# A change to a kernel

A Trainium2 kernel in Tile. Each change is traced through the code before it is run; then its result is given, and at the end why.

## The inputs

From the reference program:

~~~python
D_MODEL = 1024
BATCH = 1
SEQ = 2048
DEPTH = 1
DEC_BATCH = 8
DEC_SEQ = 16
PAST_LEN = 512
CHUNK = 64
HEAD_DIM = 64
N_FOX = 6
N_RWKV = 6
N_MEM = 4
W_FOX = N_FOX * HEAD_DIM
W_RWKV = N_RWKV * HEAD_DIM
W_MEM = N_MEM * HEAD_DIM
D_MIX = W_FOX + W_RWKV + W_MEM
N_MEM_TOK = 256
LORA_W = 32
LORA_A = 32
Q_BLOCK = 128
NORM_EPS = 1e-6
GN_EPS = 64e-5
FOX_COLS = 4 * W_FOX + N_FOX
RWKV_COLS = 4 * W_RWKV + LORA_W + LORA_A
MEM_COLS = 2 * W_MEM
N_IN = FOX_COLS + RWKV_COLS + MEM_COLS
kernel_name = "fox_rwkv7_memxattn_streaming_step"
_drawn_inputs = setup_inputs
def setup_inputs(seed: int = 0) -> dict:
    key = jax.random.key(seed)
    ks = iter(jax.random.split(key, 48))
    def nrm(shape, s=1.0):
        return s * jax.random.normal(next(ks), shape, jnp.float32)
    def gain(shape):
        return 1.0 + 0.05 * nrm(shape)
    return {
        "x_prompt": nrm((BATCH, SEQ, D_MODEL)),
        "x_sample": nrm((DEC_BATCH, DEC_SEQ, D_MODEL)),
        "mem_prompt": nrm((BATCH, N_MEM_TOK, D_MODEL)),
        "cache_fox_k": nrm((DEPTH, DEC_BATCH, PAST_LEN, N_FOX, HEAD_DIM)),
        "cache_fox_v": nrm((DEPTH, DEC_BATCH, PAST_LEN, N_FOX, HEAD_DIM)),
        "cache_fox_logf": jax.nn.log_sigmoid(2.0 + nrm((DEPTH, DEC_BATCH, PAST_LEN, N_FOX))),
        "cache_mem_k": nrm((DEPTH, DEC_BATCH, N_MEM_TOK, N_MEM, HEAD_DIM)),
        "cache_mem_v": nrm((DEPTH, DEC_BATCH, N_MEM_TOK, N_MEM, HEAD_DIM)),
        "state_rwkv": nrm((DEPTH, DEC_BATCH, N_RWKV, HEAD_DIM, HEAD_DIM), 0.3),
        "state_rwkv_shift": nrm((DEPTH, DEC_BATCH, 1, RWKV_COLS)),
        "norm_g": gain((DEPTH, D_MODEL)),
        "w_in": nrm((DEPTH, D_MODEL, N_IN), D_MODEL ** -0.5),
        "fox_q_g": gain((DEPTH, HEAD_DIM)),
        "fox_k_g": gain((DEPTH, HEAD_DIM)),
        "fox_b_f": 2.0 + 0.1 * nrm((DEPTH, N_FOX)),
        "rwkv_mu": jax.random.uniform(next(ks), (DEPTH, RWKV_COLS), jnp.float32, 0.1, 0.9),
        "rwkv_w0": -0.5 + 0.5 * nrm((DEPTH, W_RWKV)),
        "rwkv_w_up": nrm((DEPTH, LORA_W, W_RWKV), 0.3 * LORA_W ** -0.5),
        "rwkv_a0": 0.1 * nrm((DEPTH, W_RWKV)),
        "rwkv_a_up": nrm((DEPTH, LORA_A, W_RWKV), 0.5 * LORA_A ** -0.5),
        "rwkv_k_k": 0.85 + 0.05 * nrm((DEPTH, W_RWKV)),
        "rwkv_k_a": gain((DEPTH, W_RWKV)),
        "rwkv_r_k": 0.1 * nrm((DEPTH, W_RWKV)),
        "rwkv_gn_w": gain((DEPTH, W_RWKV)),
        "rwkv_gn_b": 0.01 * nrm((DEPTH, W_RWKV)),
        "mem_norm_g": gain((DEPTH, D_MODEL)),
        "w_mem_kv": nrm((DEPTH, D_MODEL, 2 * W_MEM), D_MODEL ** -0.5),
        "mem_q_g": gain((DEPTH, HEAD_DIM)),
        "mem_k_g": gain((DEPTH, HEAD_DIM)),
        "w_out": nrm((DEPTH, D_MIX, D_MODEL), D_MIX ** -0.5),
    }
def setup_inputs(seed=0):
    import zlib
    import numpy as np
    out = dict(_drawn_inputs(seed))
    spreads = {}
    factors = {'cache_fox_logf': 3.513,
     'fox_q_g': 21.475,
     'rwkv_k_k': 89.248,
     'rwkv_gn_w': 4.286,
     'rwkv_gn_b': 34.599,
     'mem_q_g': 21.369}
    for name, (base, spread) in spreads.items():
        noise = np.random.default_rng([zlib.crc32(name.encode()), seed]).standard_normal(out[name].shape)
        drawn = base * np.exp(spread * noise) if base else spread * noise
        out[name] = __import__('jax').numpy.asarray(drawn.astype(out[name].dtype))
    for name, factor in factors.items():
        out[name] = (out[name] * factor).astype(out[name].dtype)
    return out
~~~

## The kernel

This version passes the check below. Parts that the changes do not touch are left out, as marked.

~~~python
import collections
import math
from contextlib import ExitStack
import concourse.bass as bass
import concourse.tile as tile
from concourse import mybir
from concourse._compat import with_exitstack
F32 = mybir.dt.float32
F32R = mybir.dt.float32r
BF16 = mybir.dt.bfloat16
AF = mybir.ActivationFunctionType
ALU = mybir.AluOpType
AX = mybir.AxisListType
D = 1024
KC = 8
XKB = 8
# ... lines 17 to 30 left out
NT = 2176
NTT = 17
FQ, FK, FV, FG = 0, 384, 768, 1158
RW = 1542
LORA = RW + 1152
RG = RW + 1216
MQ, MG = 3142, 3398
# ... lines 38 to 41 left out
V_G, V_MG, V_MU, V_W0, V_A0, V_KK, V_KA, V_RK, V_GNW, V_GNB = 0, 8, 16, 29, 32, 35, 38, 41, 44, 47
NV = 50
@with_exitstack
def kernel_body(ctx: ExitStack, tc: tile.TileContext, I: dict, O: dict):
    nc = tc.nc
    V, S, G, PE, SY = nc.vector, nc.scalar, nc.gpsimd, nc.tensor, nc.sync
    VG = G if VGP else V
    def mm(out, lhsT, rhs, start=True, stop=True):
        PE.matmul(out, lhsT, rhs, start=start, stop=stop, skip_group_check=True)
    def tt(e, out, a, b, op):
        e.tensor_tensor(out=out, in0=a, in1=b, op=op)
    def stt(out, a, s, b, op0, op1):
        V.scalar_tensor_tensor(out=out, in0=a, scalar=s, in1=b, op0=op0, op1=op1)
    def ts(e, out, a, s1, s2, op0, op1):
        e.tensor_scalar(out=out, in0=a, scalar1=s1, scalar2=s2, op0=op0, op1=op1)
    def bc(ap, shape):
        while len(ap.shape) < len(shape):
            ap = ap.unsqueeze(len(ap.shape))
        return ap.to_broadcast(shape)
    M, A_, SUB, MAX = ALU.mult, ALU.add, ALU.subtract, ALU.max
# ... lines 62 to 69 left out
    fg_d = dt("fg_d", [384, NT])
    mg_d = dt("mg_d", [256, NT])
# ... lines 72 to 76 left out
    ident = ct("ident", [128, 128])
    SY.dma_start(ident, I["ident"])
    vec = ct("vec", [128, NV])
    SY.dma_start(vec, I["vec"])
    gains = ct("gains", [128, 2, 64])
    bf_b = ct("bf_b", [128, 6])
    SY.dma_start(bf_b, I["fox_b_f"].partition_broadcast(128))
# ... lines 84 to 86 left out
    fl = ct("fl", [128, NTT, 6])
    ncn_c = ct("ncn", [128, 6])
    nck = ct("nck", [128, 6, 16])
    off = ct("off", [128, 16, 6])
# ... lines 91 to 96 left out
    def rsqrt_small(out, ssum, n, scale, eps):
        ts(V, out, ssum, scale, eps, M, A_)
        tt(G, out, out, mhalf[:, :n], ALU.pow)
    with ExitStack() as p1:
        c1 = pools(p1, "c1")
        rv = pools(p1, "rv")
        sm = pools(p1, "sm", bufs=2)
        ce = pools(p1, "ce")
        rw = pools(p1, "rw")
        xs_ = pools(p1, "xs")
# ... lines 107 to 115 left out
        ts(V, omu, vec[:, V_MU:V_MU + 13], -1.0, 1.0, M, A_)
        vh = c1t("vh", [128, 24])
        HW0, HA0, NKK, HKK, HKA, OHKA, GW5, GB5 = 0, 3, 6, 9, 12, 15, 18, 21
        for dst, src, s1, s2 in ((HW0, V_W0, 0.5, 0.0), (HA0, V_A0, 0.5, 0.0), (NKK, V_KK, -1.0, 0.0),
                                 (HKK, V_KK, 0.5, 0.0), (HKA, V_KA, 0.5, 0.0), (OHKA, V_KA, -0.5, 1.0),
                                 (GW5, V_GNW, 0.5, 0.0), (GB5, V_GNB, 0.5, 0.0)):
            ts(V, vh[:, dst:dst + 3], vec[:, src:src + 3], s1, s2, M, A_)
        WUP = c1t("WUP", [96, 2, 384], F32R, ce)
        shp = c1t("shp", [128, 13, 8])
        SY.dma_start(shp, I["shiftT"])
# ... lines 126 to 143 left out
        pj = pools(p1, "pj", bufs=3, space=bass.MemoryType.PSUM)
# ... lines 145 to 147 left out
        def wd_load(*parts, src="w_in"):
            where, n = [], 0
            for c0, w in parts:
                if where and where[-1][0] + where[-1][1] == c0:
                    where[-1][1] += w
                else:
                    where.append([c0, w, n])
                n += w
            key = (src, *parts)
            kept = split.get(key)
            if kept is None and src == "w_in":
                split[key] = dt(f"w{len(split)}_d", [256, 8 * n])
            hl = [[], []]
            for j, k0 in enumerate(range(0, KC, 4)):
                both = ws.tile([128, 2, 4, 256], F32R, tag="hl", name="w")
                flat = both.rearrange("p a k c -> p (a k c)")[:, :8 * n]
                hi, lo = (flat[:, 4 * n * a:4 * n * (a + 1)].rearrange("p (k c) -> p k c", c=n) for a in range(2))
                if kept is not None:
                    SY.dma_start(flat.bitcast(F32), kept[128 * j:128 * j + 128])
                else:
                    raw = ws.tile([128, 4, 256], F32, tag="w", name="wraw", bufs=WRAW)[:, :, :n]
                    for c0, w, o in where:
                        SY.dma_start(raw[:, :, o:o + w], I[src][128 * k0:128 * (k0 + 4), c0:c0 + w].rearrange("(k p) c -> p k c", p=128))
                    S.copy(hi, raw)
                    tt(G, lo, raw, hi.bitcast(F32), SUB)
                    if key in split:
                        SY.dma_start(split[key][128 * j:128 * j + 128], flat.bitcast(F32))
                hl[0].append(hi)
                hl[1].append(lo)
            return hl
        def proj_d(hl, c, m, xk, off, n):
            out = pj.tile([128, 512], F32, tag="pj", name="pjd")
            for k in range(KC):
                for a, b in ((0, 0), (0, 1), (1, 0)):
                    mm(out[:m, :n], hl[a][k // 4][:, k % 4, c:c + m], xk[k][:, b, off:off + n],
                       start=(k == 0 and a + b == 0), stop=(k == KC - 1 and a == 1))
            return out
        def spans(tok0, off, n):
            a = min(max(512 - off, 0), n)
            return [(o, m, t) for o, m, t in ((0, a, tok0 + off), (a, n - a, TP)) if m]
        def prep_x(tok0, n, xtok, xT, gcol, tiles=None, between=lambda: None):
            nt = n // 128
            first = n == 640
            ssq = sm.tile([128, 2, 8], F32, tag="ssq", name="ssq")
            rsq = sm.tile([128, 8], F32, tag="rsq", name="rsq")
            rb = xs_.tile([128, 512], F32, tag="rb", name="rb")
            rb4 = sm.tile([128, 512], F32, tag="nsq", name="rb4", bufs=1) if first else None
            xk, raws = [], []
            for t0, t1 in ((0, 2), (2, 5)) if first else ((0, nt),):
                c0, c1 = 128 * t0, 128 * t1
                if first:
                    m = c1 - c0
                    sqs = [rv.tile([128, 8, 256], F32, tag="gm", name="xsq", bufs=2)] if not t0 else [
                        rv.tile([128, 5, 384], F32, tag="gm", name="xsq", bufs=2), rv.tile([128, 3, 384], F32, tag="su", name="xsq2")]
                    pq = ps.tile([128, 512], F32, tag="ra", name="pq")
                    if not t0:
                        threes = [ws.tile([128, 2, 4, 256], F32, tag="hl", name="xraw").rearrange("p x a b -> p (x a b)")[
# ... lines 205 to 207 left out
                    for j, k in enumerate((0, 3, 6, 7)):
                        for a, w, r0 in spans(tok0, c0, m):
                            SY.dma_start(threes[j][:, :, c0 + a:c0 + a + w],
                                         xT[128 * k:128 * (k + threes[j].shape[1]), r0:r0 + w].rearrange("(k p) t -> p k t", p=128))
                    for k in range(KC):
                        sq = sqs[k // 5 if t0 else 0][:, k % 5 if t0 else k, :]
                        S.activation(sq, raws[k][:, c0:c1], AF.Square)
                        if k:
                            tt(V, sqs[0][:, 0, :], sqs[0][:, 0, :], sq, A_)
                    for t in range(t1 - t0):
                        mm(pq[:, t:t + 1], sqs[0][:, 0, 128 * t:128 * t + 128], one1, start=t == 0)
                    rsqrt_small(rsq[:, t0:t1], pq[:, 0:t1 - t0], t1 - t0, 1.0 / D, EPS)
                else:
                    for t in range(t0, t1):
                        r0 = tok0 + 128 * t
                        for j in range(2):
                            xt = xs_.tile([128, 512], F32, tag="xraw", name="xt", bufs=3)
                            SY.dma_start(xt, xtok[r0:r0 + 128, 512 * j:512 * j + 512])
                            S.activation(xt, xt, AF.Square, accum_out=ssq[:, j, t:t + 1])
                    tt(V, ssq[:, 0, :nt], ssq[:, 0, :nt], ssq[:, 1, :nt], A_)
                    rsqrt_small(rsq[:, t0:t1], ssq[:, 0, t0:t1], t1 - t0, 1.0 / D, EPS)
                pb = (ps if first else pj).tile([128, 512], F32, tag="ra" if first else "pj", name="pb")
                for t in range(t0, t1):
                    mm(pb[:, 128 * t - c0:128 * t - c0 + 128], rsq[:, t:t + 1].to_broadcast([128, 128]), ident)
# ... lines 232 to 234 left out
                for k in range(KC):
                    if not t0:
                        xk.append(tiles[k] if tiles else xs_.tile([128, 2, 640], F32R, tag="xk", name="xk", bufs=XKB))
                        if not first:
                            raws.append(xs_.tile([128, 512], F32, tag="xraw", name="xraw", bufs=3))
                            SY.dma_start(raws[k][:, :n], xT[128 * k:128 * (k + 1), tok0:tok0 + n])
                    raw, hl = raws[k], xk[k]
                    for r_, o, a, b in cuts:
                        stt(raw[:, a:b], raw[:, a:b], vec[:, gcol + k:gcol + k + 1], r_[:, a - o:b - o], M, M)
                    S.copy(hl[:, 0, c0:c1], raw[:, c0:c1])
                    tt(G if k % 2 else V, hl[:, 1, c0:c1], raw[:, c0:c1], hl[:, 0, c0:c1].bitcast(F32), SUB)
# ... lines 246 to 261 stand in the diff
                if it == 3:
                    S.copy(sho[:m, ci, 8:9], out[:m, npr - 1:npr])
                if off + n > 512:
                    sp = out[:m, npr:n].rearrange("p (s t) -> p s t", t=16)
                    S.copy(sho[:m, ci, 0:8], sp[:, :, 15])
                    xss = (rv if key in "gv" else rw).tile([128, 128], F32, tag="xssk" if key == "l" else "xss" + key, name="xss" + key, bufs=3)
                    x3 = xss[:m, :].rearrange("p (s t) -> p s t", t=16)
                    S.activation(x3[:, :, 1:16], sp[:, :, 0:15], AF.Identity, scale=mu)
                    G.tensor_copy(x3[:, :, 0], shp[:m, ci, :])
                    stt(x3, sp, om, x3, M, A_)
# ... lines 272 to 290 stand in the diff
                for j in range(2):
                    tmp = rw.tile([32, 512], F32, tag=("e1", "e3")[j], name="ltmp")[:, :n]
                    S.activation(tmp, src[32 * j:32 * j + 32, :n], AF.Identity if j else AF.Tanh)
                    hi = LW[0:32, j, off:off + n]
                    V.tensor_copy(hi, tmp)
                    V.tensor_copy(LW[64:96, j, off:off + n], hi.bitcast(F32))
                    tt(V, LW[32:64, j, off:off + n], tmp, hi.bitcast(F32), SUB)
        state = {"n": 0}
        quarters = [(0, 0), (1, 1), (0, 1), (1, 0)]
        def at(h, a=0):
            return slice(64 * (h ^ a), 64 * (h ^ a) + 64)
        def per_head(sq, nt):
# ... lines 303 to 307 left out
            r = sm.tile([128, 8], F32, tag="inv", name="inv")[:, :2 * nt]
            V.tensor_copy(r, pss[:, :2 * nt])
            return r
        def spread(out, r, nt):
            n = 2 * nt
            pt = ps.tile([128, 512], F32, tag="ra", name="spt")
            PE.transpose(pt[0:n, 0:128], r, ident)
            rr = sm.tile([8, 128], F32, tag="spr", name="spr", bufs=1)[:n]
# ... lines 316 to 320 left out
        def rwkv_in(p, k, r, v, g, sample, tok0):
# ... lines 322 to 346 left out
            stt(gt, e5, 1.0, g, A_, M)
            ts(V, e1, e1, 0.5, 0.5, M, A_)
            V.tensor_tensor_scan(e2, reset[:, 512:640] if sample else reset[:, 0:512], e1, 0.0, M, A_)
# ... lines 350 to 353 left out
            wc = sm.tile([128, 8], F32, tag="wc", name="wc")
# ... lines 355 to 359 left out
            ts(G, e5, e3, col(HKA), col(OHKA), M, A_)
            tt(G, e5, k, e5, M)
            stt(e3, e3, 1.0, iw, A_, M)
# ... lines 363 to 368 left out
            for c0 in range(0, nch, 4):
# ... lines 370 to 374 left out
                for h in range(2):
                    tt(V, gm[:, h, c0:c0 + cn, :], gp[h][:, :cn, :],
                       maskG[:, 1 if sample else 0, :].unsqueeze(1).to_broadcast([128, cn, 128]), M)
# ... lines 378 to 397 left out
            for t in range(1, 15):
                w = tmp[:nl, :t * (15 - t)].rearrange("p (a b) -> p a b", b=15 - t)
                tt(V, w, bc(yt[:, 0:t, t:t + 1], [nl, t, 15 - t]),
                   yt[:, t:t + 1, t + 1:].to_broadcast([nl, t, 15 - t]), M)
                tt(V, yt[:, 0:t, t + 1:], yt[:, 0:t, t + 1:], w, A_)
# ... lines 403 to 407 left out
            return p, sample, n, nch, tok0, ar, xtb, xd, gm, wc, gt, bv, bk, v
        def rwkv_mid(p, sample, n, nch, tok0, ar, xtb, xd, gm, wc, gt, bv, bk, v):
# ... lines 410 to 413 left out
            else:
# ... lines 415 to 427 left out
                stt(xd[:, :, 16:32], gp[:, 8:16, 16:32], first16, xd[:, :, 16:32], M, A_)
# ... lines 429 to 455 left out
            if sample:
                sS, um_so = (two[:, j].rearrange("p (c h s v) -> p c h s v", c=2, h=2, s=4) for j in range(2))
                uv = rv.tile([128, 2, 2, 64], F32, tag="x1", name="sU")
                for h in range(2):
                    for c in range(2):
                        SY.dma_start(sS[64 * h:64 * h + 64, c, h, :, :],
                                     I["stateT"][4 * c:4 * c + 4, 2 * p + h].rearrange("s k v -> k s v"))
# ... lines 463 to 465 left out
            turn = lambda to, src, h: mm(to, src, ident[at(h), at(h)])
# ... lines 467 to 469 left out
            for c in range(nch):
                for h in range(2):
                    turn(pv[at(h, 1), c, :], v[at(h), 64 * c:64 * c + 64], h)
                    if not sample:
                        turn(pa[at(h), c, :], ar[at(h), 0, 64 * c:64 * c + 64], h)
            for h in range(2):
                S.copy(uv[at(h, 1), h], pv[at(h, 1), :nch])
                if sample:
                    S.copy(sS[at(h, 1), :, h], uv[at(h, 1), h].unsqueeze(2).to_broadcast([64, 2, 4, 64]))
# ... lines 479 to 486 left out
            for c in range(nch):
                for h, a in quarters:
                    turn(pt[h][at(h, a), c, :], bk[at(h), c, a, :], h)
            for h in range(2):
                S.copy(bt[:, h, :nch], pt[h][:, :nch])
            if sample:
                return p, sample, n, nch, tok0, ar, xtb, gm, bt, wc, gt, bv, (sS, uv, um_so)
            return p, sample, n, nch, tok0, ar, xtb, gm, bt, wc, gt, bv, (uv, zr)
        def rwkv_scan(p, sample, n, nch, tok0, ar, xtb, gm, bt, wc, gt, bv, su):
            ch3 = lambda ap: ap.rearrange("p (c t) -> p c t", t=64)
            if sample:
# ... lines 498 to 500 left out
                m4 = seqm.unsqueeze(2).to_broadcast([128, 4, 64])
                for c in range(nch):
# ... lines 503 to 506 left out
                    pb = sm.tile([128, 64], F32, tag="pb", name="pb_")
                    w = sm.tile([128, 4, 64], F32, tag="w4", name="w4", bufs=1)
                    tt(V, w, pp_.rearrange("p (s v) -> p s v", v=64), m4, M)
                    V.tensor_reduce(out=pb, in_=w.rearrange("p s v -> p v s"), op=A_, axis=AX.X)
# ... lines 511 to 515 left out
                    for h in range(2):
                        tt(V, um[:, h], uv[:, h, c, :].unsqueeze(1).to_broadcast([128, 4, 64]), m4, M)
                    for h in range(2):
                        mm(pS[at(h)], bt[:, h, c, :], um[:, h])
                    for h in range(2):
                        rr = at(h)
                        w = sm.tile([128, 4, 64], F32, tag="w4", name="w4b", bufs=1)
                        tt(V, w[rr], sS[rr, c, h, :, :], bc(wc[rr, 4 * c:4 * c + 4], [64, 4, 64]), M)
                        tt(V, so[rr, c], w[rr], pS[rr].rearrange("p (s v) -> p s v", v=64), A_)
# ... lines 525 to 530 left out
                return p, sample, n, nch, tok0, gt, bv, py, so
# ... lines 532 to 542 left out
            for a in range(2):
# ... lines 544 to 547 left out
                if a:
                    tt(V, ya, pz, ch3(ar[:, 1, :n]), A_)
# ... lines 550 to 562 left out
            for c in range(8):
# ... lines 564 to 566 left out
                stt(dst, cur, wc[:, c:c + 1], pS[:, c, :], M, A_)
# ... lines 568 to 572 left out
            return p, sample, n, nch, tok0, gt, bv, py, None
        def rwkv_out(p, sample, n, nch, tok0, gt, bv, py, so):
# ... lines 575 to 584 left out
            spread(sq, r, nt)
            stt(ysb, ysb, vh[:, GW5 + p:GW5 + p + 1], sq, M, M)
            stt(bv, bv, vh[:, GB5 + p:GB5 + p + 1], ysb, A_, A_)
            tt(V, bv, bv, gt, M)
            SY.dma_start(o_d[384 + 128 * p:384 + 128 * (p + 1), tok0:tok0 + n], bv)
            if sample:
                for c in range(2):
                    pt = pg.tile([128, 512], F32, tag="gr", bufs=2, name="pst")
                    for s in range(4):
                        PE.transpose(pt[0:64, 128 * s:128 * s + 128], so[:, c, s, :], ident)
                    sst = rv.tile([64, 4, 2, 64], F32, tag="gm", name="sst", bufs=2)
# ... lines 596 to 608 stand in the diff
        def targets(what, t, nt):
            if what in "KV":
                return [rows(x, t, nt) for x in ((mk_d, O["mk_p"]) if what == "K" else (mv_d, O["mv_p"]))]
            r = [rows({"q": q_d, "k": k_d, "v": v_d, "m": mq_d}[what], t, nt)]
            if what in "kv":
                r.append(rows(O[f"f{what}_s"], 0, 1) if t == 16 else rows(O[f"f{what}_p"], t, nt))
            return r
        def normed(o_, whats):
            nt, nh = o_.shape[1], o_.shape[2]
            sq = sm.tile([128, 8, 64], F32, tag="nsq", name="nsq", bufs=1)[:, :nt * nh]
            s4 = sq.rearrange("p (t h) d -> p t h d", h=nh)
            S.activation(s4, o_, AF.Square)
            r_ = sm.tile([128, 8], F32, tag="nr", name="nr")[:, :nt * nh]
            V.tensor_reduce(out=r_, in_=sq, op=A_, axis=AX.X)
# ... lines 623 to 627 left out
            for j, w in enumerate(whats):
                tt(G, o_[:, :, n * j:n * j + n], s4[:, :, n * j:n * j + n],
                   GAIN[w].unsqueeze(1).unsqueeze(1).to_broadcast([128, nt, n, 64]), M)
        def put(out, parts, t0):
            nt, n = out.shape[1], len(parts)
            o_ = sm.tile([128, 512], F32, tag="qk", name="qk")[:, :128 * nt * n].rearrange("p (t c) -> p t c", t=nt)
            h4 = lambda ap: ap.rearrange("p t (h d) -> p t h d", d=64)
            whats = [w for w, _ in parts]
            S.copy(o_, out)
            n = sum(GAIN[w] is not None for w in whats)
            if n:
                normed(h4(o_[:, :, :128 * n]), whats[:n])
            spans_ = [(0, 2, parts[0])] if len(parts) == 2 and parts[1] == (whats[0], parts[0][1] + 128) else [
                (j, 1, x) for j, x in enumerate(parts)]
            for j, m, (w, c) in spans_:
                for dst in targets(w, t0, nt):
                    SY.dma_start(dst[:, :, c:c + 128 * m], o_[:, :, 128 * j:128 * (j + m)])
# ... lines 645 to 652 stand in the diff
                for t in range(m):
# ... lines 654 to 674 stand in the diff
                th = sm.tile([128, 512], F32, tag="gth", name="gth")[:, :nb]
                S.activation(th, out[:, :nb], AF.Tanh, scale=0.5)
                stt(th, th, 1.0, out[:, :nb], A_, M)
# ... lines 678 to 690 stand in the diff
                SY.dma_start(dst[:, 1, :], I[b].partition_broadcast(128))
            ts(V, qg8, qg8, 0.125, None, M, ALU.bypass)
            mg, mG = (x.rearrange("p a b -> p (a b)") for x in (maskG, I["maskG"]))
            for dst, src in ((bones, I["bones"]), (mg, mG), (reset[:, 0:512], I["reset"][:, 0:512]),
                             (reset[:, 512:640], I["reset"][:, 512:640])):
                raw = xs_.tile([128, 512], F32, tag="xraw", name="craw", bufs=3)[:, :src.shape[1]]
                SY.dma_start(raw, src)
                S.copy(dst, raw)
            stt(centre, bones.bitcast(F32), -1.0 / 64, ident, M, A_)
            SY.dma_start(seqm, I["seqm"])
            SY.dma_start(first16, I["first16"])
            for j, n in enumerate(("w_up", "a_up")):
                raw = xs_.tile([128, 512], F32, tag="xraw", name="uraw", bufs=3)[0:32, 0:384]
                SY.dma_start(raw, I[n])
                S.copy(WUP[0:32, j, :], raw)
                S.copy(WUP[32:64, j, :], WUP[0:32, j, :].bitcast(F32))
                tt(V, WUP[64:96, j, :], raw, WUP[0:32, j, :].bitcast(F32), SUB)
        def forget():
            tri = sm.tile([128, 2, 128], F32, tag="nsq", name="tri", bufs=1)
            SY.dma_start(tri, I["tri"])
            tl = sm.tile([128, 512], F32, tag="gth", name="forget")
            lf, *w = (tl[:, 102 * j:102 * j + 102] for j in range(4))
            flf = fl.rearrange("p t h -> p (t h)")
# ... lines 714 to 716 left out
            ts(V, w[1], w[0], 1.0, 2.0, M, A_)
# ... lines 718 to 721 left out
            for d_ in (15, 13, 11, 9, 7, 5, 3):
                stt(w[2], w[2], 1.0 / d_, w[1], A_, M)
            stt(w[2], w[2], 1.0, w[0], A_, M)
            V.tensor_scalar_min(lf, flf, 0.0)
            stt(lf, w[2], -2.0, lf, M, A_)
# ... lines 727 to 731 left out
            mm(pc[:, 96:192], one1.to_broadcast([128, 128]), lf[:, 0:96])
# ... lines 733 to 735 left out
            V.memset(off[:, 0, :], 0.0)
            for t in range(1, 16):
                tt(V, off[:, t, :], off[:, t - 1, :], tot[:, t - 1, :], A_)
            tt(V, nck.rearrange("p h t -> p t h"), pc[:, 0:96].rearrange("p (t h) -> p t h", h=6), off, A_)
# ... lines 740 to 742 left out
            PE.transpose(pn[0:96, 0:128], nck.rearrange("p h t -> p (h t)"), ident)
            nr = sm.tile([96, 2, 128], F32R, tag="w4", name="nr", bufs=1)
            S.copy(nr[:, 0], pn[0:96, 0:128])
            tt(V, nr[:, 1], pn[0:96, 0:128], nr[:, 0].bitcast(F32), SUB)
            on = sm.tile([96, 128], F32, tag="nsq", name="on", bufs=1)
# ... lines 748 to 751 left out
        def memory_x():
# ... lines 753 to 755 left out
            memx.extend(prep_x(0, 256, I["mem"], I["memT"], V_MG, tiles))
        def last_columns():
            V.memset(sho[64:128, 12, :], 0.0)
            for c0 in range(0, 13, 4):
                cn = min(4, 13 - c0)
                pt = ps.tile([128, 512], F32, tag="ra", name="psh")
                for c in range(cn):
                    PE.transpose(pt[0:9, 128 * c:128 * c + 128], sho[:, c0 + c, :], ident)
                shr = sm.tile([128, 512], F32, tag="gth", name="shr")[0:9]
                S.copy(shr[:, :128 * cn], pt[0:9, :128 * cn])
                for a, m, to in (((0, 512, 512 * (c0 // 4)),), ((0, 512, 512),), ((0, 128, 1024), (128, 384, 1216)),
                                 ((0, 64, 1152),))[c0 // 4]:
                    for src, rr in ((O["rh_s"], slice(0, 8)), (O["rh_p"], slice(8, 9))):
                        SY.dma_start(src[:, to:to + m], shr[rr, a:a + m])
        waiting, scanned, scols = [], [], []
        def finish():
            if waiting:
                scanned.append(rwkv_scan(*rwkv_mid(*waiting.pop())))
        def output():
            while scanned:
                rwkv_out(*scanned.pop())
        for it in range(4):
            samp = it == 0
# ... lines 779 to 803 stand in the diff
                if (it, p) in SAMP:
                    output()
                    finish()
                    q = SAMP.index((it, p))
                    waiting.append(rwkv_in(q, *scols[q], True, TP))
                if (it, p) == (3, 2):
                    last_columns()
                mine = others[CUT[it][p]:CUT[it][p + 1]]
                for j, f in enumerate(mine):
                    if j == min(OUT, len(mine) - 1):
                        output()
                    if it == 3 and p == 2:
                        if j == FIN:
                            finish()
                        if j == MX:
                            memory_x()
                        if j >= len(mine) - 2:
# ... lines 821 to 827 stand in the diff
        for p in range(3):
            PE.transpose(pt[0:64, 128 * p:128 * p + 128], ST[:, p, :], ident)
        sst = rv.tile([64, 6, 64], F32, tag="gm", name="sstp", bufs=2)
        S.copy(sst, pt[0:64, 0:384].rearrange("p (h k) -> p h k", k=64))
        SY.dma_start(O["rs_p"].rearrange("h v k -> v h k"), sst)
    with ExitStack() as p2:
        lt = pools(p2, "lt", bufs=2)
        c2 = pools(p2, "c2")
        def c2t(name, shape, dtype=F32):
            return c2.tile(shape, dtype, tag=name, name=name)
        wk = pools(p2, "wk", bufs=2)
        k0 = pools(p2, "k0", bufs=2)
# ... lines 840 to 847 left out
        SY.dma_start(negm, I["negm"])
        NB = c2t("NB", [128, 4, 6, 16])
        for qb in range(4):
            tt(V, NB[:, qb], nck, bc(off[:, 4 * qb, :], [128, 6, 16]), A_)
# ... lines 852 to 855 left out
        S.copy(idr, ident)
# ... lines 857 to 862 left out
        SY.dma_start(cl, I["clf"])
        one48 = lt.tile([48, 512], F32, tag="ob", name="one48")
        V.memset(one48, 1.0)
        V.tensor_tensor_scan(cl, one48, cl, 0.0, M, A_)
# ... lines 867 to 872 left out
        def split_keys(k1, k2, src, n):
            src = src[:, :n]
            S.copy(k1[0:64, :n], src)
            S.copy(k2[0:64, :n], src)
            tt(V, k2[64:128, :n], src, k1[0:64, :n].bitcast(F32), SUB)
            G.memset(k1[64:128, :n].bitcast(F32), 0.0)
        def turned_in(src, n):
            t_ = c2.tile([128, 4, 128], F32, tag="tok", name="tok", bufs=3)[:, :n // 128]
            SY.dma_start(t_, src.rearrange("(t p) c -> p t c", p=128))
            pt = qa.tile([128, 512], F32, tag="pt", bufs=PTB, name="pt")
            for t in range(n // 128):
                PE.transpose(pt[:, 128 * t:128 * t + 128], t_[:, t, :], ident)
# ... lines 885 to 911 left out
        def mem_keys(U, hp):
            cs = slice(128 * hp, 128 * hp + 128)
            def step():
# ... lines 915 to 923 left out
            return [step]
        def queries(U, q, qsrc, qb, hp, fox):
# ... lines 926 to 928 left out
            def load():
# ... lines 930 to 937 left out
                for h in range(2):
                    src = pt[64 * h:64 * h + 64]
                    S.copy(q["Q1"][h][0:64], src)
                    S.copy(q["Q2"][h][64:128], src)
                    tt(V, q["Q2"][h][0:64], src, q["Q1"][h][0:64].bitcast(F32), SUB)
                    G.memset(q["Q1"][h][64:128].bitcast(F32), 1.0)
                q["mx"] = wk.tile([128, 2, 4, qb + 1 if fox else 1], F32, tag="mx" + s_, name="mx", bufs=1 + fox)
            def fox_max(h, t, c0, nk):
                n = min(512, nk - c0)
                pm = (qb_.tile([128, 512], F32, tag="pm", name="pm", bufs=PMB) if hp or qb else
                      qa.tile([128, 512], F32, tag="pt", bufs=PTB, name="pm"))
                mm(pm[:, :n], q["Q1"][h][:, 128 * t:128 * t + 128], U["K1"][c0 // 512][h][:, :n])
                to = q["mx"][:, h, t, c0 // 512:c0 // 512 + 1]
                if c0 + n == nk:
                    V.tensor_tensor_reduce(out=pm[:, :n], in0=pm[:, :n], in1=mneg[:, 512 - n:], scale=1.0,
                                           scalar=-3.0e38, op0=A_, op1=MAX, accum_out=to)
# ... lines 954 to 962 left out
            def negate():
# ... lines 964 to 968 left out
                for h in range(2):
                    if fox:
                        ts(V, q["mr"][:, :, 32 * h], mx[:, h], off[:, 4 * qb, 2 * hp + h:2 * hp + h + 1], -1.0, A_, M)
# ... lines 972 to 974 left out
                pr = qa.tile([128, 512], F32, tag="pt", bufs=PTB, name="pr")
# ... lines 976 to 988 left out
        def attend(U, q, qb, hp, fox, gsrc, dst):
# ... lines 990 to 993 left out
            def scores(kt, h):
# ... lines 995 to 999 left out
                if fox and kt >= 4 * qb:
                    tt(V, pS[:, c0:c0 + 128], pS[:, c0:c0 + 128], negm[:, 2, :], A_)
# ... lines 1002 to 1008 left out
            def values(kt, h):
# ... lines 1010 to 1012 left out
                Ph, Pl = P.pop((kt, h))
# ... lines 1014 to 1017 left out
                if kt == last - 1:
# ... lines 1019 to 1030 left out
                    else:
                        if not h:
                            R["pd"] = qa.tile([128, 512], F32, tag="pt", bufs=PTB, name="pd")
                        mm(R["pd"][64 * h:64 * h + 64], one1[64 - 64 * h:65 - 64 * h].to_broadcast([1, 64]), rs)
            def step(i):
# ... lines 1036 to 1062 left out
            return [lambda i=i: step(i) for i in range(len(seq) + LAG)], [ending] if dst is None else [sums, out]
        def sample(fox, hp):
            nk = 512 if fox else 256
            qsrc, ckT, cv, gsrc = (q_d, I["cfkT"], I["cfv"], fg_d) if fox else (mq_d, I["cmkT"], I["cmv"], mg_d)
# ... lines 1067 to 1069 left out
            def load():
# ... lines 1071 to 1083 left out
                pt = qa.tile([128, 512], F32, tag="pt", bufs=PTB, name="pt3")
                for j in range(1 + fox):
                    PE.transpose(pt[:, 128 * j:128 * j + 128], qt[:, j, :], ident)
                R["qk"] = m[:, 512:768].rearrange("p (a b) -> p a b", b=128)
                S.copy(R["qk"][:, 0:1 + fox, :], pt[:, 0:128 + 128 * fox].rearrange("p (a b) -> p a b", b=128))
            def masked(h):
                rr = slice(64 * h, 64 * h + 64)
                D = R["D", h] = big("sD")
# ... lines 1092 to 1103 left out
            def soft(h):
# ... lines 1105 to 1108 left out
                sb = R["sb"] = R["D", h][:, 640:1280]
                st = wk.tile([128, 4], F32, tag="st3", name="st3")
                if fox:
                    V.tensor_tensor_reduce(out=sb[:, 0:512], in0=pS, in1=R["nbp"][:, h, :], scale=1.0, scalar=-3.0e38,
                                           op0=A_, op1=MAX, accum_out=st[:, 0:1])
                    pN = qb_.tile([128, 512], F32, tag="pm", name="pN3", bufs=PMB)
                    dg = R["D", h][:, 1920:2048]
                    ts(V, dg, ident, ncn_c[:, hh:hh + 1], None, M, ALU.bypass)
                    mm(pN[:, 0:128], R["qk"][rr, 0, :], R["qk"][rr, 1, :], stop=False)
                    mm(pN[:, 0:128], one1.to_broadcast([128, 128]), dg, start=False)
                    V.tensor_tensor_reduce(out=sb[:, 512:640], in0=pN[:, 0:128], in1=negm[:, 1, :], scale=1.0,
                                           scalar=st[:, 0:1], op0=A_, op1=MAX, accum_out=st[:, 1:2])
                    src = sb
                else:
                    V.tensor_reduce(out=st[:, 1:2], in_=pS[:, :nk], op=MAX, axis=AX.X)
                    src = pS[:, :nk]
                ts(V, st[:, 2:3], st[:, 1:2], -1.0, None, M, ALU.bypass)
                S.activation(sb[:, :nall], src, AF.Exp, bias=st[:, 2:3], accum_out=st[:, 3:4])
                V.reciprocal(st[:, 3:4], st[:, 3:4])
                ts(V, sb[:, :nall], sb[:, :nall], st[:, 3:4], None, M, ALU.bypass)
            def turn(h):
                PT = R["PT", h] = R["D", h][:, 1280:1920].rearrange("p (a b) -> p a b", b=128)
                for g0 in range(0, nall // 128, 4):
                    gn = min(4, nall // 128 - g0)
                    pt = qa.tile([128, 512], F32, tag="pt", bufs=PTB, name="pt3b")
                    for t in range(gn):
                        PE.transpose(pt[:, 128 * t:128 * t + 128], R["sb"][:, 128 * (g0 + t):128 * (g0 + t) + 128], ident)
                    S.copy(PT[:, g0:g0 + gn, :], pt[:, :128 * gn].rearrange("p (a b) -> p a b", b=128))
            def values():
                po = qa.tile([128, 512], F32, tag="pt", bufs=PTB, name="po3")
# ... lines 1139 to 1148 left out
            def out():
                r0 = 128 * hp + (0 if fox else 768)
                SY.dma_start(o_d[r0:r0 + 128, TP:NT], R["gt"])
            r = [load]
            for h in range(2):
                r += [lambda f=f, h=h: f(h) for f in (masked, soft, turn)]
            return r + [values, out]
        def unit(U, hp, qb, fox):
            cs, qs = slice(128 * hp, 128 * hp + 128), slice(512 * qb, 512 * qb + 512)
            r0 = 128 * hp + (0 if fox else 768)
            dst = None if fox and (hp, qb) == (2, 3) else o_d[r0:r0 + 128, qs]
            q = {}
            return (queries(U, q, (q_d if fox else mq_d)[qs, cs], qb, hp, fox),
                    *attend(U, q, qb, hp, fox, (fg_d if fox else mg_d)[cs, qs], dst))
        def out_weights(ks):
            W = {}
            def load(k):
                raw = lp.tile([128, D], F32, tag="xo", name="wr")
                SY.dma_start(raw, I["w_out"][128 * k:128 * k + 128, :])
# ... lines 1168 to 1171 left out
        def project(W, ks, t, xsrc, dst):
            n = len(ks)
            ts_ = slice(128 * t, 128 * t + 128)
            def load():
                ot = lt.tile([128, 5, 128], F32, tag="ot", name="ot", bufs=1)[:, :n]
                for a, k in enumerate(ks):
                    if a == 0 or k != ks[a - 1] + 1:
                        m = next((b for b in range(a + 1, n) if ks[b] != ks[b - 1] + 1), n) - a
                        SY.dma_start(ot[:, a:a + m], o_d[128 * k:128 * (k + m), ts_].rearrange("(k p) t -> p k t", p=128))
                W["x", t] = xt = lp.tile([128, D], F32, tag="xo", name="xo")
                SY.dma_start(xt, xsrc[ts_, :])
# ... lines 1183 to 1185 left out
            def half(j):
                xt, oh = W["x", t], W["o", t]
                js = slice(512 * j, 512 * j + 512)
                py = qa.tile([128, 512], F32, tag="pt", bufs=PTB, name="py")
# ... lines 1190 to 1193 left out
                tt(V, xt[:, js], py, xt[:, js], A_)
# ... lines 1195 to 1197 left out
        def project_last(W, held):
            ys, ohs = {}, {}
            def load(j):
                y = big("y2").rearrange("p (t c) -> p t c", t=2)
                r0 = 1536 + 256 * j
                SY.dma_start(y, y_d[r0:r0 + 256].rearrange("(t p) c -> p t c", p=128))
                ys[j] = y
            def rows_in(t):
                ot = lt.tile([128, 5, 128], F32, tag="ot", name="ot", bufs=1)[:, 0:2]
                ts_ = slice(1536 + 128 * t, 1664 + 128 * t)
                SY.dma_start(ot, o_d[0:256, ts_].rearrange("(k p) t -> p k t", p=128))
# ... lines 1209 to 1211 left out
            def split():
                ohs["held"] = hl = lt.tile([128, 2, 5, 128], F32R, tag="oh", name="oh")[:, :, 0:4]
                src = held["ob"].rearrange("p (t c) -> p t c", t=4)
# ... lines 1215 to 1219 left out
                py = qa.tile([128, 512], F32, tag="pt", bufs=PTB, name="py")
# ... lines 1221 to 1262 left out
        at, mix = 0, []
# ... lines 1264 to 1286 left out
        mix.sort(key=lambda x: x[:3])
# ... lines 1288 to 1293 left out
_TICK = 10240 / 3
# ... lines 1295 to 1317 left out
def _columns(off, dims, memo={}):
    key = (off, tuple(map(tuple, dims)))
    if key not in memo:
        at = [off]
# ... lines 1322 to 1329 left out
def _touched(i):
    r = []
    for w, aps in ((0, i.ins), (1, i.outs)):
        for s in aps:
# ... lines 1334 to 1336 left out
            t, dims, off = ap.tensor, [list(x) for x in ap.ap], ap.offset
# ... lines 1338 to 1343 left out
            else:
# ... lines 1345 to 1351 left out
                if c0 + cols >= n:
                    rows, c0, cols = rows + (c0 + cols) // n, 0, n - 1
                r.append((w, t.name, None, (r0, r0 + rows + 1), (1 << c0 + cols + 1) - (1 << c0)))
    return r
class _Op:
    def __init__(self, i, eng):
# ... lines 1358 to 1363 left out
        if eng == "PE":
            x, w = ins[:2]
            wide = str(i.ins[0].dtype) == "dt.float32"
# ... lines 1367 to 1388 left out
        wide = sum(k > 1 and "SB" in space(a) for k, a in zip(sizes, ins))
# ... lines 1390 to 1480 left out
class _Array:
    def __init__(self):
        self.shape, self.free, self.base, self.last, self.turned, self.cells = None, {}, 0, -1e9, -1e9, {}
# ... lines 1484 to 1495 left out
    def run(self, c, ready):
# ... lines 1497 to 1507 left out
        t0, t1 = s / _TICK, (s + max(own, 1)) / _TICK
# ... lines 1509 to 1518 left out
        self.before = before = [sorted({node[j] for k in m for j in deps[k]} - {x}) for x, m in enumerate(nodes)]
# ... lines 1520 to 1535 left out
        self.after = [sorted({q for n in used[x] for q in over.get(pool[n], ())}) for x in range(count)]
        self.spent = [self.length([self.cost[k] for k in m], e) for m, e in zip(nodes, of)]
        self.below, gate = [0] * count, {}
# ... lines 1539 to 1558 left out
        at, rank = 0, []
# ... lines 1560 to 1566 left out
def _schedule(p, rank, stay, loose=()):
# ... lines 1568 to 1594 left out
    while len(order) < count:
# ... lines 1596 to 1598 left out
        for e, xs in cand.items():
            b = None
            for x in xs:
# ... lines 1602 to 1604 left out
                if e == "PE":
                    c = cost[nodes[x][0]]
                    s, key = array.starts(c, r)
# ... lines 1608 to 1671 left out
        for j, at in why[x]:
            late[j] = min(late[j], late[x] - (at - start[j]))
    return total, start, late
def _arrange(nc, tc, pools):
# ... lines 1676 to 1686 left out
    at = {}
# ... lines 1688 to 1690 left out
    out, part = [], []
    for i in list(nc.cur_bb.bb.instructions):
        if "Boundary" in type(i).__name__:
            out += sorted(part, key=lambda x: at[x.name]) + [i]
            part = []
# ... lines 1696 to 1711 left out
def _layout(a):
# ... lines 1713 to 1737 left out
    cols = [a["norm_g"][0].reshape(8, 128).T, a["mem_norm_g"][0].reshape(8, 128).T,
# ... lines 1739 to 1748 left out
    it, tt = np.meshgrid(i % 64, i % 64, indexing="ij")
# ... lines 1750 to 1766 left out
def _build(arrays):
# ... lines 1768 to 1770 left out
    ins = {n[3:]: nc.dram_tensor(n, v.shape, _mybir.dt.from_np(v.dtype), kind="ExternalInput").ap()
# ... lines 1772 to 1782 left out
~~~

## The check

Each version is built for the chip and then run in the instruction-level simulator with its race detector on. The run must end, and the outputs must be finite and agree with the reference within bounds. A version can fail by a data race, a semaphore race, a deadlock, NaN or inf, wrong values, a read of memory that it has not written, or a refusal by the build. The simulator fills memory that was never written with NaN and refuses most reads of bytes that still belong to an earlier tile. Tile gives a tile its slot at its first write; tiles of one tag take their slots in the order in which the code first writes them, while other ready work may be reordered; a deadlock over slots is found when the kernel is built.

## Change 1, to the kernel above

~~~diff
--- before.py
+++ after.py
@@ -246,16 +246,14 @@
                 if not t0:
                     between()
             return xk
-        def shifted(hl, c, m, ci, xk, blocks, it, key, extra=0, tok0=0):
+        def shifted(source, m, ci, blocks, it, key):
             xs = (rv if key in "gv" else rw).tile([128, 513], F32, tag="xsk" if key == "l" else "xs" + key, name="xs" + key,
                                                    bufs=2 if key in "gv" else 1)
             G.tensor_copy(xs[:m, 0:1], carry[:m, ci:ci + 1])
             mu, om = vec[:m, V_MU + ci:V_MU + ci + 1], omu[:m, ci:ci + 1]
             xss = None
             for off, n in blocks:
-                out = proj_d(hl, c, m + extra, xk, off, n)
-                if extra:
-                    forget_cols(out[64:70, :n], spans(tok0, off, n))
+                out = source(off, n)
                 npr = min(512 - off, n)
                 S.activation(xs[:m, off + 1:off + npr + 1], out[:m, :npr], AF.Identity, scale=mu)
                 stt(xs[:m, off:off + npr], out[:m, :npr], om, xs[:m, off:off + npr], M, A_)
@@ -272,19 +270,13 @@
             if it < 3:
                 G.tensor_copy(carry[:m, ci:ci + 1], xs[:m, 512:513])
             return xs[:m, 0:512], xss
-        def forget_cols(src, where):
-            n = sum(x[1] for x in where)
-            sb = sm.tile([128, 512], F32, tag="gth", name="fsb")[64:70, :n]
-            S.copy(sb, src)
-            pt = pj.tile([128, 512], F32, tag="pj", name="pf")
-            for t in range(n // 128):
-                PE.transpose(pt[:, 6 * t:6 * t + 6], sb[:, 128 * t:128 * t + 128], ident[64:70, 64:70])
-            for a, m, r0 in where:
-                t0, t1, nt = a // 128, r0 // 128, m // 128
-                tt(V, fl[:, t1:t1 + nt, :], pt[:, 6 * t0:6 * (t0 + nt)].rearrange("p (t h) -> p t h", h=6),
-                   bf_b.unsqueeze(1).to_broadcast([128, nt, 6]), A_)
-        def lora_in(hl, xk, blocks, it, tok0):
-            xs, xss = shifted(hl, 0, 64, 12, xk, blocks, it, "l", 6, tok0)
+        def lora_in(sb, blocks, it):
+            def turned_(off, n):
+                pt = pj.tile([128, 512], F32, tag="pj", name="plo")
+                for t in range(n // 128):
+                    PE.transpose(pt[0:64, 128 * t:128 * t + 128], sb[:, off // 128 + t, :], ident)
+                return pt
+            xs, xss = shifted(turned_, 64, 12, blocks, it, "l")
             for src, off, n in ((xs, 0, 512), (xss, 512, 128)):
                 if src is None:
                     continue
@@ -596,13 +588,6 @@
                     S.copy(sst, pt[0:64, :].rearrange("p (s h k) -> p s h k", h=2, k=64))
                     for h in range(2):
                         SY.dma_start(O["rs_s"][4 * c:4 * c + 4, 2 * p + h].rearrange("s v k -> v s k"), sst[:, :, h, :])
-        turned = []
-        def after(*step):
-            if turned:
-                f, *args = turned.pop()
-                f(*args)
-            if step:
-                turned.append(step)
         GAIN = {"q": qg8[:, 0, :], "m": qg8[:, 1, :], "k": gains[:, 0, :], "K": gains[:, 1, :], "v": None, "V": None}
         def rows(ap, t0, nt):
             return ap[128 * t0:128 * (t0 + nt)].rearrange("(t p) c -> p t c", p=128)
@@ -645,8 +630,7 @@
         def columns(parts):
             base = {"q": FQ, "k": FK, "v": FV, "m": MQ, "K": 0, "V": 256}
             return [(base[w] + c, 128) for w, c in parts]
-        def wide(parts, xk, nt, t0):
-            hl = wd_load(*columns(parts), src="w_mem" if parts[0][0] in "KV" else "w_in")
+        def token_major(hl, xk, nt, n):
             for a in range(0, nt, 2):
                 m = min(2, nt - a)
                 out = pj.tile([128, 2, 256], F32, tag="pj", name="pjt")
@@ -654,21 +638,21 @@
                     ts_ = slice(128 * (a + t), 128 * (a + t) + 128)
                     for k in range(KC):
                         for x, y in ((0, 0), (0, 1), (1, 0)):
-                            mm(out[:, t], xk[k][:, x, ts_], hl[y][k // 4][:, k % 4],
+                            mm(out[:, t, :n], xk[k][:, x, ts_], hl[y][k // 4][:, k % 4],
                                start=k == 0 and x + y == 0, stop=k == KC - 1 and x == 1)
-                put(out[:, :m], parts, 16 if a == 4 else t0 + a)
-        def narrow(hl, c, part, xk, blocks, tok0):
-            for off, nb in blocks:
-                out = proj_d(hl, c, 128, xk, off, nb)
-                sb = sm.tile([128, 512], F32, tag="gth", name="tsb")[:, :nb]
-                S.copy(sb, out[:, :nb])
-                after(turn, sb, off, nb, part, tok0)
-        def turn(sb, off, nb, part, tok0):
-            pt = pj.tile([128, 512], F32, tag="pj", name="ptok")
-            for t in range(nb // 128):
-                PE.transpose(pt[:, 128 * t:128 * t + 128], sb[:, 128 * t:128 * t + 128], ident)
-            for a, m, r0 in spans(tok0, off, nb):
-                put(pt[:, a:a + m].rearrange("p (t c) -> p t c", c=128), [part], r0 // 128)
+                yield a, m, out[:, :m]
+        def wide(parts, xk, nt, t0):
+            hl = wd_load(*columns(parts), src="w_mem" if parts[0][0] in "KV" else "w_in")
+            for a, m, out in token_major(hl, xk, nt, 256):
+                put(out, parts, 16 if a == 4 else t0 + a)
+        def first_wide(hl, xk, nt, t0):
+            sb = sm.tile([128, 512], F32, tag="gth", name="lsb")[:, :64 * nt].rearrange("p (t c) -> p t c", c=64)
+            for a, m, out in token_major(hl, xk, nt, 198):
+                t = 16 if a == 4 else t0 + a
+                S.copy(sb[:, a:a + m], out[:, :, 128:192])
+                tt(V, fl[:, t:t + m, :], out[:, :, 192:198], bf_b.unsqueeze(1).to_broadcast([128, m, 6]), A_)
+                put(out[:, :, 0:128], [("m", 128)], t)
+            return sb
         def gate(hl, c, dst, xk, blocks, tok0):
             for off, nb in blocks:
                 out = proj_d(hl, c, 128, xk, off, nb)
@@ -678,13 +662,10 @@
                 for a, m, r0 in spans(tok0, off, nb):
                     SY.dma_start(dst[:, r0:r0 + m], th[:, a:a + m])
         def pair(xk, blocks, tok0, *two):
-            at = lambda w, c: {"f": FG, "g": MG, "m": MQ}[w] + c
+            at = lambda w, c: {"f": FG, "g": MG}[w] + c
             hl = wd_load(*((at(w, c), 128) for w, c in two))
             for j, (w, c) in enumerate(two):
-                if w == "m":
-                    narrow(hl, 128 * j, (w, c), xk, blocks, tok0)
-                else:
-                    gate(hl, 128 * j, (fg_d if w == "f" else mg_d)[c:c + 128], xk, blocks, tok0)
+                gate(hl, 128 * j, (fg_d if w == "f" else mg_d)[c:c + 128], xk, blocks, tok0)
         def constants():
             for dst, a, b in ((qg8, "fox_q_g", "mem_q_g"), (gains, "fox_k_g", "mem_k_g")):
                 SY.dma_start(dst[:, 0, :], I[a].partition_broadcast(128))
@@ -779,25 +760,27 @@
             tok0, n = 512 * it, 640 if samp else 512
             blocks = [(0, 256), (256, 384)] if samp else [(0, 512)]
             lora = []
-            xk = prep_x(tok0, n, I["x"], I["xT"], V_G, between=lambda: lora.append(wd_load((LORA, 64), (FV + 384, 6))))
-            lora_in(*lora, xk, blocks, it, tok0)
+            xk = prep_x(tok0, n, I["x"], I["xT"], V_G, between=lambda: lora.append(wd_load((MQ + 128, 128), (LORA, 64), (FV + 384, 6))))
+            nt, t0 = n // 128, 4 * it
+            lsb = first_wide(*lora, xk, nt, t0)
             if not it:
                 constants()
+            lora_in(lsb, blocks, it)
             if it == 3:
                 forget()
-            nt, t0 = n // 128, 4 * it
             others = [lambda p=p: wide(p, xk, nt, t0) for p in (
                 (("q", 0), ("q", 128)), (("q", 256), ("m", 0)), (("k", 0), ("k", 128)), (("v", 0), ("v", 128)),
                 (("k", 256), ("v", 256)))]
             others += [lambda p=p: pair(xk, blocks, tok0, *p) for p in (
-                (("m", 128), ("f", 0)), (("f", 128), ("f", 256)), (("g", 0), ("g", 128)))]
+                (("f", 0), ("f", 128)), (("f", 256), ("g", 0)), (("g", 128),))]
             for p in range(3):
                 finish()
                 cols = {}
                 for two in ((("k", RW + 384, 3), ("r", RW, 0)), (("v", RW + 768, 6), ("g", RG, 9))):
                     hl = wd_load(*((c0 + 128 * p, 128) for _, c0, _ in two))
                     for j, (key, _, ci) in enumerate(two):
-                        cols[key] = shifted(hl, 128 * j, 128, ci + p, xk, blocks, it, key)
+                        cols[key] = shifted(lambda off, n, hl=hl, j=j: proj_d(hl, 128 * j, 128, xk, off, n), 128, ci + p,
+                                            blocks, it, key)
                 waiting.append(rwkv_in(p, *(cols[x][0] for x in "krvg"), False, tok0))
                 if samp:
                     scols.append([cols[x][1] for x in "krvg"])
@@ -821,7 +804,6 @@
                             w = "KV"[j - len(mine) + 2]
                             wide(((w, 0), (w, 128)), memx, 2, 0)
                     f()
-        after()
         finish()
         output()
         pt = ps.tile([128, 512], F32, tag="ra", name="pst")
~~~

### Trace

1. Hunks in order.
 - `shifted` takes a `source(off, n)` callable instead of `hl, c, xk`; the `extra` branch goes.
 - `forget_cols` goes. `lora_in(sb, blocks, it)` transposes slices of `sb` into a `pj` tile.
 - `turned`/`after` go.
 - `wide` is split into the generator `token_major(hl, xk, nt, n)` and a caller; `narrow` and `turn` go.
 - New `first_wide`: a `gth` tile `lsb`, writes to `fl`, and `put(..., [("m", 128)], t)`.
 - `pair` keeps only gates.
 - The iteration start loads 128+64+6 columns, calls `first_wide`, then `constants()` when `it` is 0, then `lora_in`. The pairs are regrouped, and `proj_d` moves into a lambda.
 - The closing `after()` goes.

2. Weight load, first trip. The parts are (3270, 128), (2694, 64), (1152, 6). 3270+128=3398 is not 2694, and 2694+64=2758 is not 1152, so there are three pieces at offsets 0, 128 and 192, with n=198. The store is `[256, 1584]` and `flat[:, :1584]` fits in the tile's 2*4*256=2048 columns. `hi` takes 0:792 and `lo` takes 792:1584. `raw[:, :, :198]` is within 256. On later trips the key is found, and the stored layout is the one being read back. The load is right.

3. `prep_x` calls `between()` under `if not t0`, so once per iteration, including `it`=0 with its two ranges (0,2) and (2,5). `lora` therefore holds one `hl`, and `first_wide(*lora, xk, nt, t0)` binds properly.

4. PSUM shape in `token_major`. `out` is `[128, 2, 256]` fp32, 2048 bytes, one bank. `out[:, t, :198]` lies at columns 0..197 or 256..453. Does `start` for t=1 spoil t=0? The Trainium skill's PSUM page says that a starting matmul clears the bits of the bank and not the data; all 24 matmuls of t=0 are issued before it, and none follows for t=0. The sums survive.

5. Trips of `first_wide` at `it`=0, nt=5: a=0, m=2, t=0; a=2, m=2, t=2; a=4, m=1, t=16. `fl[:, 16:17, :]` is inside 17 tiles, and the sample tokens belong there. At `it`=3: t=12, then 14. Columns 0:128 are the memory queries, 128:192 the LoRA part, 192:198 the forget part, matching step 2. The vector add has one PSUM input, `out`, and one SBUF input, `bf_b`, which was loaded at the top by `SY.dma_start(bf_b, ...)`. That operand pair is legal, and `bf_b` has a writer ahead of it.

6. `lsb` is `[:, :64*nt]`, 320 columns at most out of 512. For block (0, 256) the transposes take tiles 0 and 1; for (256, 384) they take tiles 2, 3, 4. Each puts 64 rows by 128 columns in `pt`, and three use 384 columns. All five tiles of `sb` are written by `S.copy(sb[:, a:a + m], ...)` before `lora_in` is traced. `shifted` then reads `out[:64]`, which is what the transposes wrote. The `gth` tag takes one tile here, and `forget` takes its own only after `lora_in`, so two buffers of `sm` suffice.

7. The new `put` call: who writes every operand before it? `put` copies `out` into `o_`, then counts `GAIN[w] is not None`. `GAIN["m"]` is `qg8[:, 1, :]`, not None, so n=1 and `normed(..., ["m"])` runs. There it executes `tt(G, o_[...], s4[...], GAIN[w].unsqueeze(1)...to_broadcast(...), M)`, a GpSimd read of `qg8[:, 1, :]`. Is `qg8` written by then?

8. The printed writers of `qg8` are inside `constants()`: `for dst, a, b in ((qg8, "fox_q_g", "mem_q_g"), ...)`, whose `SY.dma_start(dst[:, 1, :], I[b].partition_broadcast(128))` fills row 1, and `ts(V, qg8, qg8, 0.125, None, M, ALU.bypass)`, which scales it. The changed loop reads:
 `lsb = first_wide(*lora, xk, nt, t0)`
 `if not it:`
 `    constants()`
 At `it`=0 the read is therefore traced first, three times (t=0, 2, 16), and the DMA afterwards.

9. Could the dependency tracking put the load in front? Dependencies follow program order: a read ahead of a write becomes a write-after-read edge, so the DMA waits for the read. The kernel's own `_arrange` rearranges after tracing and would have to turn that edge round to save the read. Its deciding lines are left out, but `_touched` gathers reads and writes for keeping such edges.

10. Was this already so before the change? No. The old code ran `lora_in` and its `forget_cols` ahead of `constants()`, and these used `vec`, `omu`, `carry`, `shp`, `bf_b`, `ident`: none is filled in `constants()`. The first `put` came from `wide` or `narrow` in `others`, after `constants()`. The move of memory queries into `first_wide` is what brings `qg8` forward. For `lora_in` itself, the author moved the call behind `constants()`, but `first_wide` stays ahead of it.

11. Might a left-out line preload `qg8`? Its allocation is not printed. A preload would make the DMA in `constants()` redundant, and the scaling by 0.125 is there too; even then the first iteration would use an unscaled gain. The printed lines give no earlier write.

12. Remaining places. `others` still has 5+3=8 entries, so `CUT`, `FIN` and `MX` index as before. `(("g", 128),)` unpacks to one pair, n=128, one gate. `("f",0),("f",128)` merge into one 256-wide copy. `hl=hl, j=j` are bound as defaults, so no late binding. The removed `turned` queue has no remaining user in `turn` or `narrow`, both gone. None of these adds a fault.

13. Weighing. The one fault found is certain on every schedule: the first iteration multiplies normalised memory queries by a gain tile that nothing has written. It is met at the first such read, before its NaN could reach `mq_d` and the attention output. The forecast is a read of memory never written; NaN on the way is the near alternative name for the same fault, and a refusal while building is less likely.

Verdict before the run: it reads memory that it has not written, or goes out of bounds (chance of passing: 4 in 100).

### Result

The version read memory that it had not written, or went out of bounds.

~~~text
RuntimeError: Attempt to read data for sbuf tensor qg8_77 (id: 11) accessed memory that's uninitialized
~~~

## Trying a fix

Steps 7 and 8 found it: `qg8_77` is the `qg8` tile behind `GAIN["m"]`, read by the `put` in `first_wide` at `it` 0. `constants()` must be traced before that call; preloading only `qg8` would split its load from its scaling.

~~~diff
--- before.py
+++ after.py
@@ -763,7 +763,7 @@
             xk = prep_x(tok0, n, I["x"], I["xT"], V_G, between=lambda: lora.append(wd_load((MQ + 128, 128), (LORA, 64), (FV + 384, 6))))
             nt, t0 = n // 128, 4 * it
-            lsb = first_wide(*lora, xk, nt, t0)
             if not it:
                 constants()
+            lsb = first_wide(*lora, xk, nt, t0)
             lora_in(lsb, blocks, it)
             if it == 3:
~~~

With `constants()` first, both rows of `qg8` are loaded and scaled by 0.125 before the gain multiply reads them, and `WUP` is still ready for `rwkv_in`. No tile is added; the `xraw` tiles keep their order because `first_wide` takes none. The remaining risk is a second fault hidden by the early stop, in the transposed LoRA path or in the left-out arrangement, but the shapes, slots and banks recounted in the trace fit. Chance of passing: 88 in 100.

The patched version passed the check.

The passing run confirms that calling `constants()` before `first_wide` cures the fault in the simulator, and no second fault showed; the patched version was not run on a chip. It keeps the change's token-major first projection. It gives up the order in which `first_wide` was traced ahead of the loads and copies of `maskG`, `bones`, `reset` and `WUP`; only the `qg8` loads and their scaling had to move. These could have moved together, so the try's "must" for all of `constants()` is too strict. No other printed place needs mending.

## Why change 1 failed

The deciding rule is Tile's: it takes dependencies in program order, so a write traced after a read cannot feed it. Before the change the first `put` came from `others`, after `constants()`, and that order protected the `qg8` read; the early `lora_in` and `forget_cols` did not read it.

On a chip (not run) the first iteration's memory queries `("m", 128)` would be multiplied by leftover SBUF bytes, so their results would be wrong.

The trace in hindsight. The forecast was right and by the true cause. Steps 7 and 8 decided it, and both hold. Step 9 guessed how left-out lines of `_arrange` use `_touched`; step 11 left open an unprinted preload of `qg8`. The message settles step 11, since the tensor was uninitialized when read. The trace named no second fault. That the patched version passes with the code of steps 2 to 6 and 12 unchanged supports those closings.

To carry over. When a change moves a helper call ahead of a one-time setup function, list every tile that the helper reads through its callees and tables such as `GAIN`, and check that each is written, in program order, before that read.
